# A change to a kernel

A Trainium2 kernel in raw Bass. Each change is traced through the code before it is run; then its result is given, and at the end why.

## The inputs

From the reference program:

~~~python
D_MODEL = 1024
BATCH = 1
SEQ = 2048
DEPTH = 2
DEC_BATCH = 1
DEC_SEQ = 64
PAST_LEN = 2048
F32 = jnp.float32
CHUNK = 64
Q_BLOCK = 128
EPS = 1e-6
N_EVEN = (DEPTH + 1) // 2
N_ODD = DEPTH // 2
H_A = 4
DK_A = 128
DV_A = 128
CONV_W = 4
H_B = 8
Q_LORA = 384
KV_LORA = 256
D_NOPE = 64
D_ROPE = 32
DV_B = 64
ROPE_THETA = 10000.0
H_C = 8
DK_C = 128
DV_C = 128
W_A = H_A * DV_A
W_B = H_B * DV_B
W_C = H_C * DV_C
QKV_A = H_A * (2 * DK_A + DV_A)
IN_E_SPLITS = (QKV_A, H_A, H_A, W_A, Q_LORA, KV_LORA + D_ROPE, W_B)
IN_E = QKV_A + 2 * H_A + W_A + Q_LORA + KV_LORA + D_ROPE + W_B
IN_O = 2 * H_C * DK_C + 2 * W_C
kernel_name = 'hybrid_streaming_gdn_mla_hgrn2_step'
_drawn_inputs = setup_inputs
def setup_inputs(seed: int = 0) -> dict:
    key = jax.random.key(seed)
    ks = jax.random.split(key, 32)
    D = D_MODEL
    def nrm(k, shape, s):
        return jax.random.normal(k, shape, F32) * s
    dt0 = jnp.exp(jax.random.uniform(ks[16], (N_EVEN, H_A), F32, math.log(1e-3), math.log(1e-1)))
    return {
        'x_prompt': nrm(ks[0], (BATCH, SEQ, D), 1.0),
        'x_sample': nrm(ks[1], (DEC_BATCH, DEC_SEQ, D), 1.0),
        'c_prompt': nrm(ks[2], (BATCH, D), 1.0),
        'c_sample': nrm(ks[3], (DEC_BATCH, D), 1.0),
        'cache_ckv': nrm(ks[4], (N_EVEN, DEC_BATCH, PAST_LEN, KV_LORA), 1.0),
        'cache_kr': nrm(ks[5], (N_EVEN, DEC_BATCH, PAST_LEN, D_ROPE), 1.0),
        'state_delta': nrm(ks[6], (N_EVEN, DEC_BATCH, H_A, DK_A, DV_A), 0.1),
        'state_conv': nrm(ks[7], (N_EVEN, DEC_BATCH, CONV_W - 1, QKV_A), 1.0),
        'state_hgrn': nrm(ks[8], (N_ODD, DEC_BATCH, H_C, DK_C, DV_C), 0.1),
        'w_ada': nrm(ks[9], (DEPTH, D, 3 * D), 0.5 * D ** -0.5),
        'b_ada': nrm(ks[10], (DEPTH, 3 * D), 0.01),
        'g_pre': 1.0 + nrm(ks[11], (DEPTH, D), 0.01),
        'g_post': 1.0 + nrm(ks[12], (DEPTH, D), 0.01),
        'w_in_e': nrm(ks[13], (N_EVEN, D, IN_E), D ** -0.5),
        'conv_w': nrm(ks[14], (N_EVEN, CONV_W, QKV_A), CONV_W ** -0.5),
        'a_log': jnp.log(jax.random.uniform(ks[15], (N_EVEN, H_A), F32, 1.0, 16.0)),
        'dt_bias': dt0 + jnp.log(-jnp.expm1(-dt0)),
        'g_norm_a': 1.0 + nrm(ks[17], (N_EVEN, DV_A), 0.01),
        'g_q': 1.0 + nrm(ks[18], (N_EVEN, Q_LORA), 0.01),
        'w_uq': nrm(ks[19], (N_EVEN, Q_LORA, H_B * (D_NOPE + D_ROPE)), Q_LORA ** -0.5),
        'g_kv': 1.0 + nrm(ks[20], (N_EVEN, KV_LORA), 0.01),
        'w_ukv': nrm(ks[21], (N_EVEN, KV_LORA, H_B * (D_NOPE + DV_B)), KV_LORA ** -0.5),
        'w_out_e': nrm(ks[22], (N_EVEN, W_A + W_B, D), (W_A + W_B) ** -0.5),
        'w_in_o': nrm(ks[23], (N_ODD, D, IN_O), D ** -0.5),
        'lb_logits': nrm(ks[24], (DEPTH, H_C * DK_C), 0.1),
        'g_norm_c': 1.0 + nrm(ks[25], (N_ODD, DV_C), 0.01),
        'w_out_o': nrm(ks[26], (N_ODD, W_C, D), W_C ** -0.5),
    }
def setup_inputs(seed=0):
    import zlib
    import numpy as np
    out = dict(_drawn_inputs(seed))
    spreads = {}
    factors = {'cache_ckv': 4.759,
     'cache_kr': 8.0,
     'state_hgrn': 33.696,
     'g_pre': 3.876,
     'g_post': 147.438,
     'g_norm_a': 200.0,
     'g_q': 48.417,
     'g_kv': 32.091,
     'g_norm_c': 200.0,
     'a_log': 2.97}
    for name, (base, spread) in spreads.items():
        noise = np.random.default_rng([zlib.crc32(name.encode()), seed]).standard_normal(out[name].shape)
        drawn = base * np.exp(spread * noise) if base else spread * noise
        out[name] = __import__('jax').numpy.asarray(drawn.astype(out[name].dtype))
    for name, factor in factors.items():
        out[name] = (out[name] * factor).astype(out[name].dtype)
    return out
~~~

## The kernel

This version passes the check below. Parts that the changes do not touch are left out, as marked.

~~~python
from contextlib import ExitStack
import concourse.bass as bass
from concourse import mybir
F32 = mybir.dt.float32
I32 = mybir.dt.int32
ALU = mybir.AluOpType
ACT = mybir.ActivationFunctionType
AX = mybir.AxisListType.X
P = 128
D = 1024
KD = D // P
SEQ = 2048
NT = SEQ // P
TILES = NT + 1
SAMPLE = NT
DEC = 64
CH = 64
# ... lines 18 to 20 left out
QKV = 3 * HA * DK
NCT = QKV // P
HB, NOPE, ROPE, DV = 8, 64, 32, 64
HQ = NOPE + ROPE
QL, KL = 384, 256
IN_E = 3240
HC = 8
IN_O = 4096
# ... lines 29 to 34 stand in the diff
    def __init__(self, eng, sem, per, tile):
        self.eng, self.sem, self.per, self.k = eng, sem, per, 0
        self.base = tile * per
    def did(self, ins):
        ins.then_inc(self.sem, 1)
        self.k += 1
        return self.k
    def need(self, k):
        self.eng.wait_ge(self.sem, self.base + k)
    def link(self, ins):
        self.need(self.did(ins))
    def end(self):
        assert self.k == self.per, self.k
def stage(nc, ctx):
    def sb(name, shape, dt=F32):
        return ctx.enter_context(nc.sbuf_tensor(name, shape, dt))
    def ps(name, shape=(P, 512)):
        return ctx.enter_context(nc.psum_tensor(name, list(shape), F32))
    sems = []
    def sem(name):
        sems.append(nc.alloc_semaphore(name))
        return sems[-1]
# ... lines 57 to 61 left out
def tiles_of(eng, body):
    with eng.Fori(0, NT // 2 - 1) as i:
        body(i * 2, 0, i)
        body(i * 2 + 1, 1, i)
    body(NT - 2, 0, NT // 2 - 1)
    body(NT - 1, 1, NT // 2 - 1)
    body(SAMPLE, 0, NT // 2)
# ... lines 69 to 76 left out
    body(SAMPLE, 0, NT // 2)
def last(t):
# ... lines 79 to 204 stand in the diff
        dve.wait_ge(S["x_in"][p], (i + 1) * 16)
        dve.wait_ge(S["xT"], t * 2)
        dve.tensor_tensor_reduce(xn[:, :], xt[:, p, :], xt[:, p, :], 1.0 / D, EPS,
                                 ALU.mult, ALU.add, ms[:, 0:1]).then_inc(S["x_ms"], 1)
# ... lines 209 to 237 left out
    S["x_in"] = [sem(f"{tag}_x_in0"), sem(f"{tag}_x_in1")]
# ... lines 239 to 243 left out
    dve_norm, pool_norm, _, _, _ = norm_transpose(0, keep, xt, xn, ms, rs, None, None, S)
    return lambda dve: dve_norm(dve, 0, 0, 0), lambda pool: pool_norm(pool, 0)
def in_even(nc, io, keep, scr, w, w_in, norm):
    with ExitStack() as ctx:
        sb, ps, sem = stage(nc, ctx)
# ... lines 249 to 255 left out
        kv = sb("a_kv", [P, KL + ROPE])
        cqn = sb("a_cqn", [P, 2, QL])
        kvn = sb("a_kvn", [P, 2, KL + ROPE])
# ... lines 259 to 268 stand in the diff
        xps = [ps("a_x0"), ps("a_x1")]
# ... lines 270 to 276 stand in the diff
        edge_r, rows_t, rows_out, rows_st = sem("a_edge"), sem("a_rows_t"), sem("a_rows_out"), sem("a_rows_st")
        lat_ms, lat_rs, lat = sem("a_lat_ms"), sem("a_lat_rs"), sem("a_lat")
        link, hist_in, hist_out = sem("a_link"), sem("a_hist_in"), sem("a_hist_out")
        dve_norm, pool_norm, pe_tr, act_hT, dve_hT = norm_transpose(0, keep, xt, xn, ms, rs, hT, xps, S)
        block = ctx.enter_context(nc.Block())
# ... lines 282 to 284 left out
        def _(sp):
            def load(t, p):
                if last(t):
                    sp.dma_start(xt[0:DEC, p, :], io["x_sample"][0]).then_inc(S["x_in"][p], 16)
                else:
                    sp.dma_start(xt[:, p, :], io["x_prompt"][0].rearrange("(t p) d -> t p d", p=P)[t]).then_inc(S["x_in"][p], 16)
                load_rope(t, p)
            def load_rope(t, p):
                sp.dma_start(cs[:, p, :], io["c_rope"][t]).then_inc(cs_in[p], 16)
# ... lines 294 to 301 stand in the diff
                    sp.wait_ge(lat, t)
                    load(t + 1, 1 - p)
                sp.wait_ge(silu_q, t + 1)
                sp.dma_start(scr["qkv"][t], cv[:, p, :, :]).then_inc(stored[p], 16)
                sp.wait_ge(act_out, (t + 1) * OUTS)
                sp.dma_start(scr["z"][t], z[:, p, :]).then_inc(stored[p], 16)
# ... lines 308 to 315 left out
                sp.dma_start(ck, kvn[0:n, p, 0:KL]).then_inc(stored[p], 16)
                sp.dma_start(kr, kvn[0:n, p, KL:KL + ROPE]).then_inc(stored[p], 16)
# ... lines 318 to 323 stand in the diff
                for j in range(3):
                    pool.dma_start(dst[0, 0, j].rearrange("(c p) -> p c", p=P), xp[:, :, at + j], allow_slow_non_contiguous=True).then_inc(cols, 16)
            def step(t, p, i):
                if isinstance(t, int) and t == NT - 1:
# ... lines 328 to 333 left out
                elif last(t):
                    pool.wait_ge(rows_out, 1)
                    pool.dma_start(io["s_conv"][0, 0].rearrange("j (c p) -> (j c) p", p=P), rows3[:, :]).then_inc(rows_st, 16)
                else:
                    pool_norm(pool, t + 1)
# ... lines 339 to 345 stand in the diff
            pool.wait_ge(rows_st, 16)
        @block.scalar
        def _(act):
            def step(t, p, i):
# ... lines 350 to 368 left out
                if last(t):
                    act.wait_ge(rows_t, 1)
                    act.copy(rows3[:, :], xps[0][0:3 * NCT, 0:P]).then_inc(rows_out, 1)
                act.wait_ge(conv, t + 1)
# ... lines 373 to 382 stand in the diff
            def step(t, p, i):
# ... lines 384 to 389 stand in the diff
                        for k in range(KD):
# ... lines 391 to 395 left out
                for g, (a, b) in enumerate(EVEN_GROUPS):
                    dst = bank[2] if g == 3 else bank[3 + g]
                    if g == 2 and last(t):
                        pe.wait_ge(edge_r, 1)
                        pe.transpose(xps[0][0:3 * NCT, 0:P], edge.rearrange("p j c -> p (j c)"), keep["ident"][:, :]).then_inc(rows_t, 1)
                    if g == 2:
# ... lines 402 to 414 stand in the diff
            def step(t, p, i):
                ln = Links(dve, link, 6, t)
# ... lines 417 to 445 left out
                ln.link(dve.tensor_tensor(kvn[:, p, KL:KL + ROPE], rt[:, 0, :], rt[:, 1, :], ALU.add))
                dve.wait_ge(lat_rs, t + 1)
                ln.link(dve.scalar_tensor_tensor(out=kvn[:, p, 0:KL], in0=kv[:, 0:KL], scalar=rs2[:, 1:2], in1=gkv[:, :],
                                                 op0=ALU.mult, op1=ALU.mult))
                dve.scalar_tensor_tensor(out=cqn[:, p, :], in0=cq[:, :], scalar=rs2[:, 0:1], in1=gq[:, :],
# ... lines 451 to 457 stand in the diff
    return ap.unsqueeze(2).to_broadcast([ap.shape[0], ap.shape[1], n])
def over_heads(ap, h):
    return ap.unsqueeze(1).to_broadcast([ap.shape[0], h, ap.shape[1]])
# ... lines 461 to 463 left out
def delta(nc, io, keep, scr, wk, ck, kr, pre_in):
    H = HA
    FIRST, LAST = (0, 1, 2), (3, 4)
    with ExitStack() as ctx:
        sb, ps, sem = stage(nc, ctx)
# ... lines 469 to 492 left out
        z_in, stored = [sem("d_z0"), sem("d_z1")], [sem("d_st0"), sem("d_st1")]
        const_in, ba_in, gn_in, gc_out, state_out, state_in = (sem("d_" + n) for n in ("const", "ba_in", "gn_in", "gc_out", "s_out", "s_in"))
        link = sem("d_link")
        block = ctx.enter_context(nc.Block())
# ... lines 497 to 557 left out
        def _(pool):
            for n in range(5):
                pool.tensor_copy(XI[:, n, :, :], over_heads(keep["ident"][:, :], H))
            pool.tensor_copy(T0[:, :, :], over_heads(keep["ident"][:, :], H))
            pool.tensor_copy(U0[:, :, :], over_heads(keep["ident"][:, :], H)).then_inc(R["ident"], 1)
            for t in STEPS:
                a = t + 3
                if valid(a):
                    pool.wait_ge(R["ssm"], a + 1)
                    pool.tensor_tensor(r8[:, a % 2, :], ss8[:, a % 2, :], keep["mhalf"][:, :], ALU.pow).then_inc(R["r8"], 1)
                if valid(t):
                    pool.wait_ge(R["osm"], t + 1)
                    pool.tensor_tensor(or4[:, :], os4[:, :], keep["mhalf"][:, 0:H], ALU.pow).then_inc(R["or"], 1)
# ... lines 571 to 859 left out
                dve.tensor_scalar(maskD[:, :], keep["strict"][:, :], -1.0, -1.0e4, ALU.add, ALU.mult)
                dve.tensor_scalar(maskE[:, :], keep["cums"][:, :], -1.0, 1.0e4, ALU.add, ALU.mult)
# ... lines 862 to 994 left out
def keys(nc, io, keep, scr, kT, V, wu, wu_in):
    G = 4
    tag = "kp"
    with ExitStack() as ctx:
        sb, ps, sem = stage(nc, ctx)
# ... lines 1000 to 1002 left out
        cT = sb(f"{tag}_cT", [P, 2, 4 * P])
        bT = [ps(f"{tag}_t{i}") for i in range(3)]
        bK = [ps(f"{tag}_k{i}") for i in range(4)]
        w_in = sem(f"{tag}_w_in")
# ... lines 1007 to 1009 left out
        block = ctx.enter_context(nc.Block())
# ... lines 1011 to 1013 left out
        def _(sp):
            sp.wait_ge(zeroed, 1)
            for g in range(4):
                p = g % 2
                if g >= 2:
                    sp.wait_ge(tr, g - 1)
                sp.dma_start(ck[:, p, :, :], ckd[g]).then_inc(in_[p], 16)
                sp.dma_start(kr[:, p, :, NOPE:HQ], krd[g]).then_inc(in_[p], 16)
                if g == 0:
                    for k in range(2):
                        both = io["w_ukv"][0, k * P:(k + 1) * P, :].rearrange("p (h e c) -> e p h c", e=2, c=NOPE)
                        sp.dma_start(wn[:, k, :].rearrange("p (h c) -> p h c", c=NOPE), both[0]).then_inc(w_in, 16)
                        sp.dma_start(wv[:, k, :].rearrange("p (h c) -> p h c", c=DV), both[1]).then_inc(w_in, 16)
        N = 4
        PAIRS = HB // 2
        tiles, rows, width = G, P, G * P
        @block.gpsimd
        def _(pool):
            pool.wait_ge(tr, 2)
            for k in range(3):
                pool.dma_start(wu[:, k, :], io["w_uq"][0, k * P:(k + 1) * P, :]).then_inc(wu_in, 16)
# ... lines 1035 to 1082 left out
        def _(act):
            f, n = drain(act, act.copy, 0, k_a), 0
            for g in range(N):
                act.wait_ge(tr, g + 1)
                if g:
                    act.wait_ge(mmk, n)
                act.copy(cT[:, 0, 0:width], bT[0][:, 0:width])
                act.copy(cT[:, 1, 0:width], bT[1][:, 0:width]).then_inc(tr_out, 1)
                n = f(g, n)
        @block.vector
        def _(dve):
            dve.memset(kr[:, :, :, 0:NOPE], 0.0).then_inc(zeroed, 1)
            f, n = drain(dve, dve.tensor_copy, 1, k_v), 0
            for g in range(N):
                dve.wait_ge(tr, g + 1)
                for half in kT:
                    u = dve.tensor_copy(half[NOPE:HQ, :, g * G * P:g * G * P + width],
                                        bT[2][NOPE:HQ, 0:width].unsqueeze(1).to_broadcast([ROPE, HB // 2, width]))
                u.then_inc(kr_out, 1)
                n = f(g, n)
def attention(nc, io, keep, scr, kT, V, wu, wu_in, w_out, w_out_in):
    tag = "q"
    tiles = list(range(NT))
    PAIRS = HB // 2
    with ExitStack() as ctx:
        sb, ps, sem0 = stage(nc, ctx)
        sem = lambda n: sem0(f"{tag}_{n}")
# ... lines 1110 to 1121 left out
        G = sb(f"{tag}_G", [P, HB * DV])
# ... lines 1123 to 1127 left out
        q_in, z_in, stored = ([sem(n + "0"), sem(n + "1")] for n in ("q_in", "z_in", "st"))
        cqt, cqt_out, qps, qb_out, roped, qbt, qT_out, zero = (sem(n) for n in ("cqt", "cqt_out", "qps", "qb_out", "roped", "qbt", "qT_out", "zero"))
        sc_r, mx_r, exp_r, tr_a, tr_b, pt_a, pt_b, pv_r, oU_r = (
            sem(n) for n in ("scores", "max", "exp", "tr_a", "tr_b", "pt_a", "pt_b", "pv", "oU"))
        parts, rot, sums, inv, g_r, gT, obT_r, init = (
            sem(n) for n in ("parts", "rot", "sums", "inv", "gate", "gateT", "obT", "init"))
        block = ctx.enter_context(nc.Block())
# ... lines 1135 to 1161 left out
        after = lambda z: sizes[z.m + 1] if z.m + 1 < len(sizes) else None
# ... lines 1163 to 1200 left out
        def _(pool):
            for p in range(4):
                u = pool.memset(Pr[0:CH, p, 0:NT * P].rearrange("p (t c) -> p t c", c=P)[:, :, CH:P], 0.0)
            u.then_inc(zero, 1)
# ... lines 1205 to 1335 left out
            def turn(z, j, b):
                act.wait_ge(tr_a, z.turned(j, b))
                w = min(4, z.kt - 4 * b) * P
                act.copy(PT[:, z.turned(j, b) % 2, 0, 0:w], tps[0][:, 0:w]).then_inc(pt_a, 1)
# ... lines 1340 to 1396 left out
            def turn(z, j, b):
                dve.wait_ge(tr_b, z.turned(j, b))
                w = min(4, z.kt - 4 * b) * P
                dve.tensor_copy(PT[:, z.turned(j, b) % 2, 1, 0:w], tps[1][:, 0:w]).then_inc(pt_b, 1)
# ... lines 1401 to 1439 left out
def sampled(nc, io, keep, scr, wk, ck, kr, pre_in):
    PAIRS, N = HB // 2, PAST + DEC
    GROUPS = [(g, 4, P) for g in range(4)] + [(4, 1, DEC)]
    with ExitStack() as ctx:
        sb, ps, sem0 = stage(nc, ctx)
        sem = lambda n: sem0("sl_" + n)
# ... lines 1446 to 1448 left out
        cT, krT = sb("sl_cT", [P, 2, N]), sb("sl_krT", [P, N])
        cqT = sb("sl_cqT", [P, 3, DEC])
        qn, qa, qr = sb("sl_qn", [P, HB, DEC]), sb("sl_qa", [P, 2, HB, DEC]), sb("sl_qr", [P, HB, DEC])
# ... lines 1452 to 1462 left out
        cq_in, wu_in, z_in, cs_in, stored = (sem(n) for n in ("cq_in", "wu_in", "z_in", "cs_in", "stored"))
        wkt, wkt_a, wkt_v, cqt, cqt_out, nope, qn_out, rope, qb_out, rot, roped, zt, zt_out, rt_r, qr_out, absorbed, qa_a, qa_v, init = (
            sem(n) for n in ("wkt", "wkt_a", "wkt_v", "cqt", "cqt_out", "nope", "qn_out", "rope", "qb_out", "rot", "roped", "zt", "zt_out",
                             "rt", "qr_out", "absorbed", "qa_a", "qa_v", "init"))
# ... lines 1467 to 1472 stand in the diff
        heads = lambda ap, n: ap.rearrange("p (h c) -> p h c", h=n)
# ... lines 1474 to 1478 left out
        def _(sp):
            sp.dma_start(cq[0:DEC, :], scr["cq"][SAMPLE][0:DEC, :]).then_inc(cq_in, 16)
            for k in range(3):
                sp.dma_start(wu[:, k, :], io["w_uq"][0, k * P:(k + 1) * P, :]).then_inc(wu_in, 16)
            sp.dma_start(cs[0:DEC, :], io["c_rope"][SAMPLE][0:DEC, :]).then_inc(cs_in, 16)
            sp.dma_start(zb[0:DEC, :], scr["z"][SAMPLE, 0:DEC, 512:1024]).then_inc(z_in, 16)
# ... lines 1485 to 1490 stand in the diff
            def weights():
# ... lines 1492 to 1496 left out
            def latents(g):
                _, n, rows = GROUPS[g]
                at = 2 * (g % 2)
# ... lines 1500 to 1540 left out
            def rope_columns():
                pe.wait_ge(roped, 1)
                pe.wait_ge(zt_out, 1)
                for h in range(HB):
                    mm = pe.transpose(o[0:ROPE, h * DEC:(h + 1) * DEC], qb[0:DEC, h, :], ident[0:DEC, 0:DEC])
# ... lines 1546 to 1551 stand in the diff
                    pe.wait_ge(cT_a, 5)
# ... lines 1553 to 1556 left out
                for k in range(3):
# ... lines 1558 to 1564 stand in the diff
                if n >= 2:
                    pe.wait_ge((pt_a, pt_v)[n % 2], n // 2)
            def turned(j, g):
# ... lines 1568 to 1570 left out
                _, blocks, rows = GROUPS[g]
                for i in range(blocks):
                    at = 512 * g + i * P
                    mm = pe.transpose(t[n % 2][0:rows, i * P:(i + 1) * P], Pr[:, j % 2, at:at + rows], ident[:, :])
                mm.then_inc(tr, 1)
            def products(j, g):
# ... lines 1577 to 1580 left out
                _, blocks, rows = GROUPS[g]
# ... lines 1582 to 1593 left out
            def values(j):
                pe.wait_ge(cxT_r, j + 1)
                for p in range(2):
                    for k in range(2):
                        at = (2 * j + p) * P + NOPE
# ... lines 1599 to 1630 left out
        def turn(eng, copy, a, done):
            def group(j, g):
                n = turn_no(j, g)
                if n % 2 != a:
                    return
                eng.wait_ge(tr, n + 1)
                if j >= 2 and g < 2:
                    eng.wait_ge(pv_r, j - 1)
                _, blocks, rows = GROUPS[g]
                copy(PT[0:rows, j % 2, 4 * g:4 * g + blocks, :], t[a][0:rows, 0:blocks * P].rearrange("p (i t) -> p i t", t=P)).then_inc(done, 1)
            return group
# ... lines 1642 to 1687 left out
        def _(dve):
# ... lines 1689 to 1741 left out
            for j in range(PAIRS):
# ... lines 1743 to 1747 left out
                if j + 1 < PAIRS:
# ... lines 1749 to 1754 stand in the diff
        xt = sb("c_xt", [P, 2, D])
        y = sb("c_y", [P, 2, D])
# ... lines 1757 to 1763 stand in the diff
        block = ctx.enter_context(nc.Block())
        @block.sync
        def _(sp):
# ... lines 1767 to 1775 left out
            def step(t, p, i):
                if not last(t):
                    sp.wait_ge(out, t)
                    load(t + 1, 1 - p)
                if isinstance(t, int) and t == NT - 1:
                    sp.dma_start(norm[0][:, 0, :], scr["x1"][0]).then_inc(norm[4]["x_in"][0], 16)
                sp.wait_ge(out, t + 1)
                sp.dma_start(scr["x1"][t], y[:, p, :]).then_inc(stored[p], 16)
            tiles_of(sp, step)
            sp.wait_ge(stored[0], (TILES + 1) // 2 * 16)
            sp.wait_ge(stored[1], TILES // 2 * 16)
        @block.gpsimd
        def _(pool):
# ... lines 1789 to 1838 stand in the diff
        w = [w_ahead[:, k, :] if k < AHEAD else w_rest[:, k - AHEAD, :] for k in range(KD)]
        xt, xn, ms, rs, S = norm
        hT = sb("e_hT", [P, 2, KD, P])
        r = sb("e_r", [P, 6, D])
# ... lines 1843 to 1848 left out
        bank = [ps(f"e_p{i}") for i in range(4)]
        w_in = [sem(f"e_w_in{j}") for j in range(4)]
# ... lines 1851 to 1854 left out
        block = ctx.enter_context(nc.Block())
# ... lines 1856 to 1858 left out
        def _(sp):
            def load(t, p):
                sp.dma_start(xt[:, p, :], scr["x1"][t]).then_inc(S["x_in"][p], 16)
            for j in range(4):
                cols = slice(j * D, (j + 1) * D)
                for k in range(AHEAD, KD):
                    sp.dma_start(w[k][:, cols], io["w_in_o"][0, k * P:(k + 1) * P, cols]).then_inc(w_in[j], 16)
            def step(t, p, i):
# ... lines 1867 to 1885 left out
        def _(pool):
            def step(t, p, i):
                if not last(t):
                    pool_norm(pool, t + 1)
            tiles_of(pool, step)
# ... lines 1891 to 1963 left out
                    u = dve.tensor_scalar(fg[:, h, :], sg[:, h, :], keep["lb"][:, 1, h:h + 1], keep["lb"][:, 0, h:h + 1], ALU.mult, ALU.add)
# ... lines 1965 to 1996 left out
        sb, ps, sem = stage(nc, ctx)
# ... lines 1998 to 2013 left out
        bank = [ps(f"h_b{i}") for i in range(8)]
# ... lines 2015 to 2018 left out
        q_in, v_in, z_in, stored = ([sem(f"h_{n}0"), sem(f"h_{n}1")] for n in ("q_in", "v_in", "z_in", "st"))
        x_in, gn_in, w_in, gate_in, state_out, state_in, init = (sem("h_" + n) for n in ("x_in", "gn_in", "w_in", "gate_in", "so", "si", "init"))
        block = ctx.enter_context(nc.Block())
# ... lines 2022 to 2093 left out
        def _(pool):
            def close(t, p):
                pool.wait_ge(R["ms"], t + 1)
                pool.tensor_tensor(rs[:, p:p + 1], ms[:, p, 0:1], keep["mhalf"][:, 0:1], ALU.pow).then_inc(R["rs"], 1)
            def step(t, p, i):
                if at_least(t, 0):
                    pool.wait_ge(R["os"], t + 1)
                    pool.tensor_tensor(or8[:, :], os8[:, :], keep["mhalf"][:, :], ALU.pow).then_inc(R["or"], 1)
                if at_least(t, 2):
                    close(t - 2, p)
            steps(step)(pool)
            close(SAMPLE - 1, 1)
            close(SAMPLE, 0)
# ... lines 2107 to 2302 left out
            dve.tensor_copy(IJ[:, 0, :], keep["ident"][:, :])
            dve.tensor_copy(IJ[:, 1, :], keep["ident"][:, ::-1]).then_inc(R["turn"], 1)
# ... lines 2305 to 2308 left out
                dve.tensor_copy(dst[:, 0], blocks(keep["levels"][:, n, :]))
# ... lines 2310 to 2463 left out
def program(nc, io):
    scr = {n: nc.dram_tensor("scr_" + n, list(s), F32, kind="Internal").ap() for n, s in (
        ("qkv", (TILES, P, NCT, P)), ("gc", (TILES * HA, P)), ("z", (TILES, P, D)), ("ba", (TILES, P, 8)), ("gate", (2, 2 * D)), ("cq", (TILES, P, QL)),
        ("oa", (TILES, P, 512)), ("ob", (TILES, P, 512)), ("x1", (TILES, P, D)), ("qkg", (TILES, P, 4 * D)), ("iz", (TILES, P, 2 * D)))}
    with ExitStack() as ctx:
# ... lines 2469 to 2478 stand in the diff
        even.close()
        with ExitStack() as pre:
            sb, _, sem = stage(nc, pre)
            wk, ck, kr, pre_in = sb("pre_wk", [P, 2, HB * P]), sb("pre_ck", [P, TILES, KL]), sb("pre_kr", [P, TILES, ROPE]), sem("pre_in")
# ... lines 2483 to 2485 left out
        sb, _, sem = stage(nc, mid)
# ... lines 2487 to 2495 left out
        with ExitStack() as odd:
            sb, _, sem = stage(nc, odd)
            w_ahead, ahead_in = sb("w_ahead", [P, AHEAD, IN_O]), sem("ahead_in")
            norm = norm_buffers(sb, sem, "e")
# ... lines 2500 to 2512 left out
    same = (a[:, None] // CH) == (a[None, :] // CH)
    levels = np.zeros((P, 6, P), np.float32)
    for n, b in enumerate(LEVELS):
        block = (a[:, None] // (2 * b)) == (a[None, :] // (2 * b))
# ... lines 2517 to 2538 left out
    io = {n: nc.dram_tensor(n, a.shape, F32, kind="ExternalInput").ap() for n, a in arrays.items()}
    for n, s in OUTS:
        io[n] = nc.dram_tensor(n, s, F32, kind="ExternalOutput").ap()
# ... lines 2542 to 2544 left out
~~~

## The check

Each version is built for the chip and then run in the instruction-level simulator with its race detector on. The run must end, and the outputs must be finite and agree with the reference within bounds. A version can fail by a data race, a semaphore race, a deadlock, NaN or inf, wrong values, a read of memory that it has not written, or a refusal by the build. The simulator fills memory that was never written with NaN and refuses most reads of bytes that still belong to an earlier tile.

## Change 1, to the kernel above

~~~diff
--- before.py
+++ after.py
@@ -29,6 +29,7 @@
 LEVELS = (1, 2, 4, 8, 16, 32)
 TOK = QKV
 EVEN_GROUPS = ((1536, 2048), (2048, 2440), (2440, 2728), (2728, 3240))
+EVEN_PARTS = ((0, 512), (512, 1024), (1024, 1536)) + EVEN_GROUPS
 RING = 5
 AHEAD = 6
 class Links:
@@ -79,126 +80,124 @@
     return isinstance(t, int) and t == SAMPLE
 def cond(t):
     return 1 if last(t) else 0
+def ada_products(pe, mrow, scT, w, k):
+    for j in range(6):
+        g = j % 3
+        mm = pe.matmul(mrow[32 * g:32 * g + 2, j // 3, :], scT[:, k, :], w[:, j * 512:(j + 1) * 512], start=k == 0, stop=k == KD - 1)
+    return mm
+def ada_rows(eng_copy, rows, mrow, g):
+    return eng_copy(rows[32 * g:32 * g + 2, :], mrow[32 * g:32 * g + 2, :, :].rearrange("p a b -> p (a b)"))
+def ada_turn(pe, mps, rows, ident):
+    for ct in range(24):
+        j = ct // 4
+        g, at = j % 3, j // 3 * 512 + ct % 4 * P
+        mm = pe.transpose(mps[:, 2 * ct:2 * ct + 2], rows[32 * g:32 * g + 2, at:at + P], ident[32 * g:32 * g + 2, 32 * g:32 * g + 2])
+    return mm
+def ada_columns(dve, ln, keep, md, mps, l):
+    cols = keep["cols"]
+    b, gpre, gpost = cols[:, 16 + 24 * l:40 + 24 * l], cols[:, 64 + 8 * l:72 + 8 * l], cols[:, 80 + 8 * l:88 + 8 * l]
+    ln.link(dve.tensor_tensor(md[:, :, :], mps[:, 0:48].rearrange("p (a b) -> p a b", b=2),
+                              b.unsqueeze(2).to_broadcast([P, 24, 2]), ALU.add))
+    for c in range(2):
+        dve.tensor_scalar(keep["mA"][:, l, c, :], md[:, 8:16, c], 1.0, None, ALU.add)
+        dve.tensor_copy(keep["mB"][:, l, c, :], md[:, 0:8, c])
+        u = dve.tensor_tensor(keep["gg"][:, l, c, :], md[:, 16:24, c], gpost, ALU.mult)
+    ln.link(u)
+    for c in range(2):
+        t = dve.tensor_tensor(keep["mA"][:, l, c, :], keep["mA"][:, l, c, :], gpre, ALU.mult)
+    ln.link(t)
 def modulation(nc, io, keep, w_even, even_in, norm):
     with ExitStack() as ctx:
         sb, ps, sem = stage(nc, ctx)
-        cT = sb("cT", [P, 2, KD])
-        scT = sb("scT", [P, KD, 2])
+        vec, vec2 = sb("vec", [P, P]), sb("vec2", [4 * NCT, P])
         wa = sb("wa", [P, RING, 3 * D])
-        rows = sb("rows", [2, 3 * D])
-        bT = sb("bT", [P, 2, 24])
-        gpre = sb("gpre", [P, 2, KD])
-        gpost = sb("gpost", [P, 2, KD])
-        lb = sb("lbl", [P, 2, KD])
+        rows = sb("rows", [P, 1024])
         lt = sb("lt", [P, 4, KD])
-        md = sb("md", [P, 2, 24, 2])
-        mrow = ps("mrow", [2, 6, 512])
-        mps = ps("mps", [P, 2, 512])
-        consts = sem("m_consts")
-        weights = sem("m_weights")
+        md = sb("md", [P, 24, 2])
+        mrow = ps("mrow", [P, 2, 512])
+        mps = ps("mps")
+        vps, vps2 = ps("vps"), ps("vps2")
+        ident_in, vec_in, gains_in, vec2_in = sem("m_ident"), sem("m_vec"), sem("m_gains"), sem("m_vec2")
         w_in = [sem(f"m_w{k}") for k in range(RING)]
-        rows_out, turned = sem("m_rows_out"), sem("m_turned")
-        silu = sem("m_silu")
-        used = sem("m_used")
-        link = sem("m_link")
-        lexp = sem("m_lexp")
-        lmax = sem("m_lmax")
+        vec_t, vec2_t, silu, used, rows_a, rows_v, turned = (
+            sem("m_" + n) for n in ("vec_t", "vec2_t", "silu", "used", "rows_a", "rows_v", "turned"))
+        link, lexp, lmax = sem("m_link"), sem("m_lexp"), sem("m_lmax")
         dve_first, pool_first = first_norm(keep, norm)
         block = ctx.enter_context(nc.Block())
+        by_rows = lambda ap: ap.rearrange("l (k p) -> (l k) p", p=P)
+        cols = keep["cols"]
         @block.sync
         def _(sp):
-            for j, c in enumerate((io["c_prompt"], io["c_sample"])):
-                sp.dma_start(cT[:, j, :], c.rearrange("a (k p) -> p (a k)", p=P), allow_slow_non_contiguous=True).then_inc(consts, 16)
-            sp.dma_start(keep["ident"][:, :], io["c_ident"]).then_inc(consts, 16)
-            sp.dma_start(keep["cums"][:, :], io["c_cums"]).then_inc(consts, 16)
-            sp.dma_start(keep["blk"][:, :], io["c_blk"]).then_inc(consts, 16)
-            sp.dma_start(keep["low1"][:, :], io["c_low1"]).then_inc(consts, 16)
-            sp.dma_start(keep["strict"][:, :], io["c_strict"]).then_inc(consts, 16)
-            sp.dma_start(keep["levels"][:, :, :], io["c_levels"]).then_inc(consts, 16)
-            for n in range(2 * KD):
-                if n == KD + RING:
-                    sp.dma_start(norm[0][:, 0, :], io["x_prompt"][0, 0:P, :]).then_inc(norm[4]["x_in"][0], 16)
+            sp.dma_start(keep["ident"][:, :], io["c_ident"]).then_inc(ident_in, 16)
+            for at, n in ((0, "c_prompt"), (8, "c_sample")):
+                sp.dma_start(vec[at:at + 8, :], by_rows(io[n])).then_inc(vec_in, 16)
+            sp.dma_start(vec[16:64, :], by_rows(io["b_ada"])).then_inc(vec_in, 16)
+            for n in range(KD):
                 if n >= RING:
                     sp.wait_ge(used, n - RING + 1)
-                sp.dma_start(wa[:, n % RING, :], io["w_ada"][n // KD, n % KD * P:(n % KD + 1) * P, :]).then_inc(w_in[n % RING], 16)
+                sp.dma_start(wa[:, n % RING, :], io["w_ada"][0, n * P:(n + 1) * P, :]).then_inc(w_in[n % RING], 16)
+            sp.dma_start(norm[0][:, 0, :], io["x_prompt"][0, 0:P, :]).then_inc(norm[4]["x_in"][0], 16)
+            for g, (a, b) in enumerate(EVEN_PARTS):
+                sp.dma_start(w_even[:, :, a:b], io["w_in_e"][0].rearrange("(k p) n -> p k n", p=P)[:, :, a:b]).then_inc(even_in[g], 16)
         @block.gpsimd
         def _(pool):
-            for l in range(2):
-                pool.dma_start(gpre[:, l, :], io["g_pre"][l].rearrange("(k p) -> p k", p=P), allow_slow_non_contiguous=True).then_inc(weights, 16)
-                pool.dma_start(gpost[:, l, :], io["g_post"][l].rearrange("(k p) -> p k", p=P), allow_slow_non_contiguous=True).then_inc(weights, 16)
-                pool.dma_start(bT[:, l, :], io["b_ada"][l].rearrange("(k p) -> p k", p=P), allow_slow_non_contiguous=True).then_inc(weights, 16)
-                pool.dma_start(lb[:, l, :], io["lb_logits"][l].rearrange("(k p) -> p k", p=P), allow_slow_non_contiguous=True).then_inc(weights, 16)
+            for at, n in ((64, "g_pre"), (80, "g_post"), (96, "lb_logits")):
+                pool.dma_start(vec[at:at + 16, :], by_rows(io[n])).then_inc(gains_in, 16)
+            pool.dma_start(vec2[:, :], io["conv_w"][0].rearrange("j (c p) -> (j c) p", p=P)).then_inc(vec2_in, 16)
             pool.memset(keep["ones"][:, :], 1.0)
             pool.memset(keep["mhalf"][:, :], -0.5).then_inc(silu, 1)
-            pool.wait_ge(used, KD)
-            for k in range(KD):
-                pool.dma_start(w_even[:, k, :], io["w_in_e"][0, k * P:(k + 1) * P, :]).then_inc(even_in, 16)
             pool_first(pool)
         @block.scalar
         def _(act):
-            act.wait_ge(consts, 8 * 16)
+            act.wait_ge(vec_t, 1)
             for j in range(2):
-                act.activation(scT[:, :, j], cT[:, j, :], ACT.Silu).then_inc(silu, 1)
+                a = act.activation(keep["scT"][:, :, j], vps[:, 8 * j:8 * j + 8], ACT.Silu)
+            a.then_inc(silu, 1)
             act.wait_ge(lmax, 1)
             act.activation(lt[:, 1:3, :], lt[:, 1:3, :], ACT.Exp).then_inc(lexp, 1)
-            for l in range(2):
-                act.wait_ge(used, (l + 1) * KD)
-                if l:
-                    act.wait_ge(turned, 1)
-                act.copy(rows[:, :], mrow[:, :, :].rearrange("p a b -> p (a b)")).then_inc(rows_out, 1)
+            act.wait_ge(used, KD)
+            for g in (0, 2):
+                a = ada_rows(act.copy, rows, mrow, g)
+            a.then_inc(rows_a, 1)
         @block.tensor
         def _(pe):
-            pe.wait_ge(silu, 3)
-            def turn(l):
-                for ct in range(24):
-                    mm = pe.transpose(mps[:, l, 2 * ct:2 * ct + 2], rows[:, ct * P:(ct + 1) * P], keep["ident"][0:2, 0:2])
-                mm.then_inc(turned, 1)
-            for l in range(2):
-                if l:
-                    pe.wait_ge(rows_out, l)
-                for k in range(KD):
-                    n = l * KD + k
-                    pe.wait_ge(w_in[n % RING], (n // RING + 1) * 16)
-                    for j in range(6):
-                        mm = pe.matmul(mrow[:, j, :], scT[:, k, :], wa[:, n % RING, j * 512:(j + 1) * 512], start=k == 0, stop=k == KD - 1)
-                    mm.then_inc(used, 1)
-                    if n == KD:
-                        turn(0)
-            pe.wait_ge(rows_out, 2)
-            turn(1)
+            pe.wait_ge(ident_in, 16)
+            pe.wait_ge(vec_in, 3 * 16)
+            pe.wait_ge(gains_in, 3 * 16)
+            pe.transpose(vps[:, 0:112], vec[0:112, :], keep["ident"][0:112, 0:112]).then_inc(vec_t, 1)
+            pe.wait_ge(vec2_in, 16)
+            pe.transpose(vps2[:, 0:4 * NCT], vec2[:, :], keep["ident"][0:4 * NCT, 0:4 * NCT]).then_inc(vec2_t, 1)
+            pe.wait_ge(silu, 2)
+            for k in range(KD):
+                pe.wait_ge(w_in[k % RING], (k // RING + 1) * 16)
+                ada_products(pe, mrow, keep["scT"], wa[:, k % RING, :], k).then_inc(used, 1)
+            pe.wait_ge(rows_a, 1)
+            pe.wait_ge(rows_v, 1)
+            ada_turn(pe, mps, rows, keep["ident"]).then_inc(turned, 1)
         @block.vector
         def _(dve):
             ln = Links(dve, link, 11, 0)
-            dve.wait_ge(weights, 8 * 16)
-            dve.wait_ge(consts, 8 * 16)
-            ln.link(dve.tensor_tensor(lt[:, 0, :], lb[:, 0, :], lb[:, 1, :], ALU.max))
+            dve.wait_ge(vec2_t, 1)
+            dve.tensor_copy(keep["cw"][:, :], vps2[:, 0:4 * NCT])
+            dve.wait_ge(silu, 2)
+            ln.link(dve.tensor_copy(cols[:, 16:112], vps[:, 16:112]))
+            ln.link(dve.tensor_tensor(lt[:, 0, :], cols[:, 96:104], cols[:, 104:112], ALU.max))
             for l in range(2):
-                t = dve.tensor_tensor(lt[:, 1 + l, :], lb[:, l, :], lt[:, 0, :], ALU.subtract)
+                t = dve.tensor_tensor(lt[:, 1 + l, :], cols[:, 96 + 8 * l:104 + 8 * l], lt[:, 0, :], ALU.subtract)
             t.then_inc(lmax, 1)
             dve.wait_ge(lexp, 1)
             ln.link(dve.tensor_tensor(lt[:, 0, :], lt[:, 1, :], lt[:, 2, :], ALU.add))
             ln.link(dve.reciprocal(lt[:, 3, :], lt[:, 0, :]))
-            ln.link(dve.tensor_tensor(lt[:, 1, :], lt[:, 1, :], lt[:, 3, :], ALU.mult))
+            dve.tensor_tensor(lt[:, 1, :], lt[:, 1, :], lt[:, 3, :], ALU.mult)
             ln.link(dve.tensor_tensor(lt[:, 2, :], lt[:, 2, :], lt[:, 3, :], ALU.mult))
             ln.link(dve.tensor_tensor(lt[:, 2, :], lt[:, 2, :], lt[:, 1, :], ALU.add))
             ln.link(dve.tensor_tensor(keep["lb"][:, 0, :], lt[:, 2, :], lt[:, 1, :], ALU.subtract))
             ln.link(dve.tensor_scalar(keep["lb"][:, 1, :], keep["lb"][:, 0, :], -1.0, 1.0, ALU.mult, ALU.add))
             dve_first(dve)
-            dve.wait_ge(turned, 2)
-            for l in range(2):
-                t = dve.tensor_tensor(md[:, l, :, :], mps[:, l, 0:48].rearrange("p (a b) -> p a b", b=2),
-                                      bT[:, l, :].unsqueeze(2).to_broadcast([P, 24, 2]), ALU.add)
-            ln.link(t)
-            for l in range(2):
-                for c in range(2):
-                    t = dve.tensor_scalar(keep["mA"][:, l, c, :], md[:, l, 8:16, c], 1.0, None, ALU.add)
-                    dve.tensor_copy(keep["mB"][:, l, c, :], md[:, l, 0:8, c])
-                    u = dve.tensor_tensor(keep["gg"][:, l, c, :], md[:, l, 16:24, c], gpost[:, l, :], ALU.mult)
-            ln.link(u)
-            for l in range(2):
-                for c in range(2):
-                    t = dve.tensor_tensor(keep["mA"][:, l, c, :], keep["mA"][:, l, c, :], gpre[:, l, :], ALU.mult)
-            ln.link(t)
+            dve.wait_ge(used, KD)
+            ada_rows(dve.tensor_copy, rows, mrow, 1).then_inc(rows_v, 1)
+            dve.wait_ge(turned, 1)
+            ada_columns(dve, ln, keep, md, mps, 0)
             ln.end()
 def norm_transpose(layer, keep, xt, xn, ms, rs, hT, xps, S):
     def dve_norm(dve, t, p, i):
@@ -259,10 +258,10 @@
         junk = sb("a_junk", [P, QL + KL])
         cs = sb("a_cs", [P, 2, 64])
         rt = sb("a_rt", [P, 2, ROPE])
-        cw = sb("a_cw", [P, 4, NCT])
+        cw = keep["cw"].rearrange("p (j c) -> p j c", j=4)
         gq = sb("a_gq", [P, QL])
         gkv = sb("a_gkv", [P, KL])
-        grow = sb("a_grow", [4 * KD, P])
+        grow = sb("a_grow", [2 * KD, P])
         gate_t, gate_out, gate_st = sem("a_gate_t"), sem("a_gate_out"), sem("a_gate_st")
         ms2 = sb("a_ms2", [P, 2])
         rs2 = sb("a_rs2", [P, 2])
@@ -270,7 +269,7 @@
         bank = [ps(f"a_p{i}") for i in range(6)]
         cs_in = [sem("a_cs_in0"), sem("a_cs_in1")]
         stored = [sem("a_stored0"), sem("a_stored1")]
-        const_in = sem("a_const_in")
+        const_in, delta_in = sem("a_const_in"), sem("a_delta_in")
         proj, act_out, kv_out = sem("a_proj"), sem("a_act_out"), sem("a_kv_out")
         conv, silu_q, hist = sem("a_conv"), sem("a_silu_q"), sem("a_hist")
         edge, rows3 = sb("a_edge", [P, 3, NCT]), sb("a_rows3", [3 * NCT, P])
@@ -294,8 +293,8 @@
             load_rope(0, 0)
             sp.dma_start(gq[:, :], io["g_q"][0:1, :].to_broadcast([P, QL])).then_inc(const_in, 16)
             sp.dma_start(gkv[:, :], io["g_kv"][0:1, :].to_broadcast([P, KL])).then_inc(const_in, 16)
-            for j in range(4):
-                sp.dma_start(cw[:, j, :], io["conv_w"][0, j].rearrange("(c p) -> p c", p=P), allow_slow_non_contiguous=True).then_inc(const_in, 16)
+            for n in ("cums", "blk", "low1", "strict", "levels"):
+                sp.dma_start(keep[n][:], io["c_" + n]).then_inc(delta_in, 16)
             def step(t, p, i):
                 if not last(t):
                     sp.wait_ge(S["xn"], t)
@@ -318,6 +317,7 @@
             tiles_of(sp, step)
             for p in range(2):
                 sp.wait_ge(stored[p], (TILES + 1 - p) // 2 * STORES * 16)
+            sp.wait_ge(delta_in, 5 * 16)
         @block.gpsimd
         def _(pool):
             def conv_rows(dst, at, cols):
@@ -339,7 +339,7 @@
                 pool.wait_ge(lat_ms, t + 1)
                 pool.tensor_tensor(rs2[:, :], ms2[:, :], keep["mhalf"][:, 0:2], ALU.pow).then_inc(lat_rs, 1)
             pool.wait_ge(gate_out, 1)
-            pool.dma_start(scr["gate"].rearrange("l (r p) -> (l r) p", p=P), grow[:, :]).then_inc(gate_st, 16)
+            pool.dma_start(scr["gate"][0].rearrange("(r p) -> r p", p=P), grow[:, :]).then_inc(gate_st, 16)
             tiles_of(pool, step)
             pool.wait_ge(gate_st, 16)
             pool.wait_ge(hist_out, 3 * 16)
@@ -373,10 +373,10 @@
                 act.activation(cv[:, p, :, :], cv[:, p, :, :], ACT.Silu).then_inc(silu_q, 1)
                 act.wait_ge(proj, t * 7 + 7)
                 act.activation(z[:, p, 512:1024], bank[2][:, :], ACT.Silu).then_inc(act_out, 1)
-            act.wait_ge(gate_t, 1)
-            act.copy(grow[:, :], bank[5][0:4 * KD, 0:P]).then_inc(gate_out, 1)
             act.wait_ge(S["xT"], 1)
             act_hT(act, 0, 0)
+            act.wait_ge(gate_t, 1)
+            act.copy(grow[:, :], bank[5][0:2 * KD, 0:P]).then_inc(gate_out, 1)
             tiles_of(act, step)
         @block.tensor
         def _(pe):
@@ -384,6 +384,7 @@
                 pe.wait_ge(S["hT_a"], t + 1)
                 pe.wait_ge(S["hT_v"], t + 1)
                 for g in range(3):
+                    pe.wait_ge(w_in[g], 16)
                     if g == 2:
                         pe.wait_ge(act_out, t * OUTS)
                     for c in range(4 * g, 4 * g + 4):
@@ -402,13 +403,13 @@
                         pe.wait_ge(kv_out, t)
                     if g == 3:
                         pe.wait_ge(act_out, t * OUTS + 3)
+                    pe.wait_ge(w_in[3 + g], 16)
                     for k in range(KD):
                         mm = pe.matmul(dst[:, 0:b - a], hT[:, p, k, :], w[:, k, a:b], start=k == 0, stop=k == KD - 1)
                     mm.then_inc(proj, 1)
-            pe.transpose(bank[5][0:4 * KD, 0:P], keep["gg"].rearrange("p l c k -> p (l c k)"), keep["ident"][:, :]).then_inc(gate_t, 1)
             pe_tr(pe, 0)
+            pe.transpose(bank[5][0:2 * KD, 0:P], keep["gg"][:, 0, :, :].rearrange("p c k -> p (c k)"), keep["ident"][:, :]).then_inc(gate_t, 1)
             pe.wait_ge(gate_out, 1)
-            pe.wait_ge(w_in, 16 * KD)
             tiles_of(pe, step)
         @block.vector
         def _(dve):
@@ -451,7 +452,7 @@
                                          op0=ALU.mult, op1=ALU.mult).then_inc(lat, 1)
                 ln.end()
             dve.memset(xp[:, :, 0:3], 0.0)
-            dve.wait_ge(const_in, 6 * 16)
+            dve.wait_ge(const_in, 2 * 16)
             dve_hT(dve, 0, 0)
             tiles_of(dve, step)
 def bc(ap, n):
@@ -1467,6 +1468,7 @@
         cT_t, cT_a, cT_v = sem("cT_t"), sem("cT_a"), sem("cT_v")
         sc_r, parts, mx_r, exp_r, sums, inv, tr, pt_a, pt_v, pv_r, cx_r, cxT_r, up_r = (
             sem(n) for n in ("scores", "parts", "max", "exp", "sums", "inv", "tr", "pt_a", "pt_v", "pv", "cx", "cxT", "up"))
+        rest = sem("rest")
         block = ctx.enter_context(nc.Block())
         scale = float(HQ) ** -0.5
         width = lambda b: DEC if b == 4 else 512
@@ -1485,6 +1487,12 @@
             sp.wait_ge(pt_v, (tail_no(PAIRS - 1) + 1) // 2)
             sp.dma_start(scr["ob"][SAMPLE], obT.rearrange("p j t -> p (j t)")).then_inc(stored, 16)
             sp.wait_ge(stored, 16)
+        @block.gpsimd
+        def _(pool):
+            for at in range(ROPE, P, ROPE):
+                pool.memset(qr[at:at + ROPE, :, :], 0.0)
+                u = pool.memset(krT[at:at + ROPE, :], 0.0)
+            u.then_inc(rest, 1)
         @block.tensor
         def _(pe):
             ident = keep["ident"]
@@ -1546,6 +1554,7 @@
                 mm.then_inc(rt_r, 1)
             def scores(j, b):
                 if j == 0 and b == 0:
+                    pe.wait_ge(rest, 1)
                     pe.wait_ge(qa_a, 1)
                     pe.wait_ge(qa_v, 1)
                     pe.wait_ge(qr_out, 1)
@@ -1558,7 +1567,7 @@
                     if k < 2:
                         left, right = qa[:, k, 2 * j:2 * j + 2, :], cT[:, k, 512 * b:512 * b + w]
                     else:
-                        left, right = qr[0:ROPE, 2 * j:2 * j + 2, :], krT[0:ROPE, 512 * b:512 * b + w]
+                        left, right = qr[:, 2 * j:2 * j + 2, :], krT[:, 512 * b:512 * b + w]
                     mm = pe.matmul(s[b][:, 0:w], left, right, start=k == 0, stop=k == 2)
                 mm.then_inc(sc_r, 1)
             def bank_free(n):
@@ -1749,6 +1758,7 @@
                     maxima(j + 1)
             tail(PAIRS - 1)
 def close_even(nc, io, keep, scr, w_ahead, ahead_in, w, w_in, norm):
+    ROWS, TURN, COLS, GATE = KD + 1, KD + 2, KD + 3, KD + 4
     with ExitStack() as ctx:
         sb, ps, sem = stage(nc, ctx)
         oc = sb("c_oc", [P, 2, KD, P])
@@ -1757,7 +1767,12 @@
         junk = sb("c_junk", [P, D])
         gB = sb("c_gB", [P, 2, D])
         ms, rs = sb("c_ms", [P, 1]), sb("c_rs", [P, 1])
+        rows, md, grow = sb("c_rows", [P, 1024]), sb("c_md", [P, 24, 2]), sb("c_grow", [2 * KD, P])
         bank = [ps(f"c_b{i}") for i in range(4)]
+        mrow, mps, gps = ps("c_mrow", [P, 2, 512]), ps("c_mps"), ps("c_gps")
+        ada_in = [sem(f"c_ada{k}") for k in range(KD)]
+        used, rows_r, turned, gate_t, gate_r, gate_st, link = (
+            sem("c_" + n) for n in ("used", "rows", "turned", "gate_t", "gate_r", "gate_st", "link"))
         gate_in, mm_r, y_r, ms_r, rs_r, yn, out = (sem("c_" + n) for n in ("gate_in", "mm", "y", "ms", "rs", "yn", "out"))
         in_, stored = [sem("c_in0"), sem("c_in1")], [sem("c_st0"), sem("c_st1")]
         dve_first, pool_first = first_norm(keep, norm)
@@ -1789,50 +1804,84 @@
             def step(t, p, i):
                 pool.wait_ge(ms_r, t + 1)
                 pool.tensor_tensor(rs[:, :], ms[:, :], keep["mhalf"][:, 0:1], ALU.pow).then_inc(rs_r, 1)
+            def ada(k):
+                if k >= AHEAD:
+                    pool.wait_ge(used, k - AHEAD + 1)
+                pool.dma_start(w_ahead[:, k % AHEAD, 0:3 * D], io["w_ada"][1, k * P:(k + 1) * P, :]).then_inc(ada_in[k], 16)
+            ada(0)
             for t in range(TILES):
+                if t + 1 < KD:
+                    ada(t + 1)
                 if last(t):
                     pool_first(pool)
                 step(t, t % 2, t // 2)
-                k = t // 2
-                if t % 2 and k < AHEAD:
+                n = t - KD + 1
+                if 0 <= n < AHEAD:
+                    k = (n + 2) % AHEAD
+                    pool.wait_ge(used, k + AHEAD + 1 if k < 2 else k + 1)
                     pool.dma_start(w_ahead[:, k, :], io["w_in_o"][0, k * P:(k + 1) * P, :]).then_inc(ahead_in, 16)
+                if t == GATE:
+                    pool.wait_ge(gate_r, 1)
+                    pool.dma_start(scr["gate"][1].rearrange("(r p) -> r p", p=P), grow[:, :]).then_inc(gate_st, 16)
+            pool.wait_ge(gate_st, 16)
         @block.scalar
         def _(act):
-            def step(t, p, i):
+            for t in range(TILES):
+                p = t % 2
                 act.wait_ge(mm_r, t + 1)
-                act.wait_ge(stored[p], i * 16)
+                if t >= 2:
+                    act.wait_ge(stored[p], t // 2 * 16)
                 act.copy(y[:, p, 0:512], bank[2 * p][:, :])
                 act.copy(y[:, p, 512:D], bank[2 * p + 1][:, :]).then_inc(y_r, 1)
-            tiles_of(act, step)
+                if t == ROWS - 1:
+                    act.wait_ge(used, KD)
+                    for g in range(3):
+                        a = ada_rows(act.copy, rows, mrow, g)
+                    a.then_inc(rows_r, 1)
+                if t == GATE - 1:
+                    act.wait_ge(gate_t, 1)
+                    act.copy(grow[:, :], gps[0:2 * KD, 0:P]).then_inc(gate_r, 1)
         @block.tensor
         def _(pe):
             pe.wait_ge(w_in, KD // 2 * 16)
-            def step(t, p, i):
-                pe.wait_ge(in_[p], (i + 1) * 48)
-                if p or isinstance(t, int):
+            for t in range(TILES):
+                p = t % 2
+                pe.wait_ge(in_[p], (t // 2 + 1) * 48)
+                if t >= 2:
                     pe.wait_ge(y_r, t - 1)
-                else:
-                    pe.wait_ge(y_r, t)
                 for j in range(2):
                     for k in range(KD):
                         mm = pe.matmul(bank[2 * p + j][:, :], oc[:, p, k, :], w[:, k, j * 512:(j + 1) * 512], start=k == 0, stop=k == KD - 1)
                 mm.then_inc(mm_r, 1)
-            tiles_of(pe, step)
+                if 0 < t <= KD:
+                    pe.wait_ge(ada_in[t - 1], 16)
+                    ada_products(pe, mrow, keep["scT"], w_ahead[:, (t - 1) % AHEAD, :], t - 1).then_inc(used, 1)
+                if t == TURN - 1:
+                    pe.wait_ge(rows_r, 1)
+                    ada_turn(pe, mps, rows, keep["ident"]).then_inc(turned, 1)
+                if t == GATE - 1:
+                    pe.wait_ge(link, 3)
+                    pe.transpose(gps[0:2 * KD, 0:P], keep["gg"][:, 1, :, :].rearrange("p c k -> p (c k)"), keep["ident"][:, :]).then_inc(gate_t, 1)
         @block.vector
         def _(dve):
+            ln = Links(dve, link, 3, 0)
             dve.wait_ge(gate_in, 16)
-            def step(t, p, i):
+            for t in range(TILES):
+                p = t % 2
                 if last(t):
                     dve_first(dve)
                 dve.wait_ge(y_r, t + 1)
                 dve.tensor_tensor_reduce(junk[:, :], y[:, p, :], y[:, p, :], 1.0 / D, EPS, ALU.mult, ALU.add, ms[:, :]).then_inc(ms_r, 1)
                 dve.wait_ge(rs_r, t + 1)
-                dve.wait_ge(in_[p], (i + 1) * 48)
+                dve.wait_ge(in_[p], (t // 2 + 1) * 48)
                 dve.scalar_tensor_tensor(out=y[:, p, :], in0=y[:, p, :], scalar=rs[:, 0:1], in1=gB[:, cond(t), :],
                                          op0=ALU.mult, op1=ALU.mult).then_inc(yn, 1)
                 dve.wait_ge(yn, t + 1)
                 dve.tensor_tensor(y[:, p, :], y[:, p, :], xt[:, p, :], ALU.add).then_inc(out, 1)
-            tiles_of(dve, step)
+                if t == COLS - 1:
+                    dve.wait_ge(turned, 1)
+                    ada_columns(dve, ln, keep, md, mps, 1)
+            ln.end()
 def in_odd(nc, io, keep, scr, w_ahead, ahead_in, w_rest, norm):
     with ExitStack() as ctx:
         sb, ps, sem = stage(nc, ctx)
@@ -2469,10 +2518,10 @@
         keep = {n: ctx.enter_context(nc.sbuf_tensor("k_" + n, list(s), F32)) for n, s in (
             ("ident", (P, P)), ("cums", (P, P)), ("strict", (P, P)), ("blk", (P, P)), ("low1", (P, P)),
             ("levels", (P, 6, P)), ("ones", (P, P)), ("mhalf", (P, 8)), ("lb", (P, 2, KD)),
-            ("mA", (P, 2, 2, KD)), ("mB", (P, 2, 2, KD)), ("gg", (P, 2, 2, KD)))}
+            ("mA", (P, 2, 2, KD)), ("mB", (P, 2, 2, KD)), ("gg", (P, 2, 2, KD)), ("cols", (P, 112)), ("cw", (P, 4 * NCT)), ("scT", (P, KD, 2)))}
         even = ExitStack()
         sb, _, sem = stage(nc, even)
-        w_even, even_in = sb("w_even", [P, KD, IN_E]), sem("even_in")
+        w_even, even_in = sb("w_even", [P, KD, IN_E]), [sem(f"even_in{g}") for g in range(len(EVEN_PARTS))]
         norm = norm_buffers(sb, sem, "a")
         modulation(nc, io, keep, w_even, even_in, norm)
         in_even(nc, io, keep, scr, w_even, even_in, norm)
~~~

### Trace

1. Hunks in order.
   - `EVEN_PARTS`: seven column ranges.
   - Ada helpers: `mrow`, `rows`, `mps`, `md`, `cols`.
   - `modulation`: `vec`, `vec2`, layer 0 only, new semaphores, `w_even` loaded by sp in seven parts.
   - `in_even`: `cw` from `keep`, `grow` of 16 rows, `delta_in`, gate 0 after the first hT, waits on `w_in[g]`.
   - `sampled`: Pool zeroes rows 32 to 127 of `qr` and `krT`, semaphore `rest`, K=128 in the third product.
   - `close_even`: layer 1 ada products through `w_ahead`, loops unrolled, four more PSUM banks.
   - `program`: `cols`, `cw`, `scT`, list `even_in`.

2. Is `vec` fully written before its transpose? c_prompt fills rows 0-7, c_sample 8-15, b_ada 2*24=48 rows 16-63, then three 16-row loads fill 64-111. PE waits `ident_in` 16, `vec_in` 48 and `gains_in` 48, then reads `vec[0:112, :]`. `vec2` has 4*12=48 rows, waited by `vec2_in`. Only `cols[:, 16:112]` is copied and only 16 and up is read. Bias starts at 16+24l, gains at 64+8l and 80+8l, logits at 96 and 104. All match.

3. Waits in `modulation`. `silu` gets one from Pool and one from ACT; both waits are for 2, so both increments are needed. ACT reads `vps` and DVE reads it only after `silu` 2; DVE's `vps2` is another bank. SP at n=5,6,7 waits `used` 1,2,3, and `w_in[k % RING]` is awaited at 16, then 32 for k=5..7. Links: cols, max, add, reciprocal, mult, add, subtract, tensor_scalar make 8; `ada_columns` adds 3, giving 11. The unlinked `lt[:, 1, :]` multiply shares no written bytes with the next one. It is followed by a linked one on the same in-order engine before its reader.

4. The removed `pool.wait_ge(used, KD)` used to stand between the `mhalf` memset and `pool_first`. Can Pool read `mhalf` early? `pool_first` needs the mean square, whose increment on `x_ms` comes from `dve_first`. DVE reaches that only past `dve.wait_ge(silu, 2)`, which needs the memset's increment. `close` and `step` elsewhere show that Pool's pow waits for the mean square; the body of `pool_norm` itself is left out. The order holds through DVE.

5. `ada_products`: j=0..5 give partitions 0, 32, 64 in bank 0, then the same in bank 1. Six groups are open together, each started at k=0. The Trainium skill's PSUM page says that a starting matmul clears bits per bank and 32-partition quadrant. Each group has its own pair, so nothing is cleared under another. Start partitions 0, 32, 64 are legal column tiles.

6. ACT reads quadrants 0 and 2 of `mrow` while DVE reads quadrant 1 of the same banks. The same page calls different quadrants of one bank free of collision. PE has finished by `used` 8. No conflict.

7. `ada_turn`: ct=0 has g=0, at=0; ct=4 has g=1, at=0; ct=12 has j=3, g=0, at=512; ct=23 has j=5, g=2, at=896. These are the right 128 columns, and ident's 2x2 diagonal block shares the row start. However, all 24 transposes write one bank, `mps`, from row tiles 0, 32 and 64. The skill's PSUM page warns that different row tiles must not write one bank at once, and nothing but the PE queue stands between ct=3 and ct=4. On the chip this is a real hazard. Whether the simulator's detector models two PE writes this way the code does not show; the outputs are disjoint columns, nothing accumulates, and PE matmuls complete in program order. It stays as a risk, not a finding.

8. `in_even`. The w parts: c in 4g..4g+3 covers 512g to 512g+512, awaited by `w_in[g]`; the four groups await `w_in[3 + g]`. The seven parts cover 0 to 3240 without a gap. `const_in` now counts 2. PE does `pe_tr(pe, 0)`, the gate transpose, then waits `gate_out`; ACT waits `xT`, copies, then waits `gate_t`. The orders agree. `cw` is written in modulation as j*12+c, matching `(j c)` with j=4. The five constants are awaited at 80 by SP before the stage ends; their printed readers are in later stages.

9. `sampled`. `range(32, 128, 32)` gives 32, 64, 96 for both buffers, all 2112 columns of `krT`. PE waits `rest` before the first score. Is the last memset's increment enough? Each Q7 core takes Pool instructions in its own order, and completion needs all eight, so earlier memsets are done. Rows 0 to 31 are those the old product read. The extra rows add 0*0.

10. `close_even`, `w_ahead` ring. Pool issues ada(0), then ada(t+1) for t=0..6. ada(6) at t=5 waits `used` 1, ada(7) at t=6 waits 2. From t=7 to 12, k is 2,3,4,5,0,1 with waits 3,4,5,6,7,8. Slot 0 held products 0 and 6, so 7 is right; slot 1 needs 8. `ahead_in` still totals 96. Its in_odd wait is left out; the old shared semaphore already had unordered DMAs.

11. Deadlock in `close_even`? PE at t=8 finishes product 7, `used`=8. ACT at t=8 copies y, waits 8, emits `rows_r`. PE at t=9 waits it and turns. DVE at t=10 waits `turned`; its three links let PE at t=11 transpose `gg`. DVE t=10 needs `y_r` 11, from ACT t=10, which needs `mm_r` 11 from PE t=10: already passed. ACT at t=11 copies y first, then waits `gate_t`. Pool at t=12 does its pow before waiting `gate_r`. No cycle.

12. Bank reuse: PE at t=2 waits `y_r` 1, at t=16 waits 15, matching the copy of tile t-2. ACT at t=16 waits `stored[0]` 128, eight stores. PSUM is 4+2+1+1=8 banks. `scr["gate"][1]` gets rows c*8+k, the old layout, and Pool waits `gate_st`. The reader of the gate table in this stage is left out; `gB` holds two conditions, the size of one layer.

13. Space: `close_even` prints w_ahead 98304, about 33 KB of w, 32768 in oc, xt, y and gB, and about 9 KB more; below the 208 KiB limit with norm and keep. `keep` grows by 704 bytes in every stage; the other totals cannot be formed.

14. No certain fault emerges. The riskiest new access is the `w_ahead` slot reused by `w_in_o`, closed by `pool.wait_ge(used, k + AHEAD + 1 if k < 2 else k + 1)`. The remaining doubt is step 7's row tiles in one bank, then unseen space. The forecast is a pass.

Verdict before the run: it passes the check (chance of passing: 71 in 100).

### Result

The version failed with a data race.

~~~text
PsumBankConflict: PSUM bank conflict (core 0): PE WRITE(mps) and the earlier PE WRITE(mps) both use PSUM bank 2, partitions 0-31, and nothing orders them: the earlier instruction is PE instruction #54 and engine PE is only synchronized with PE instructions through #50. PSUM collision: two Tensor Engine matmuls from different row tiles (stationary operands at SBUF partitions 0 and 32, tiling mode 32x128) write the same PSUM bank quadrant (partitions 0-127 and 0-127) without ordering. The PE array runs different row tiles of one tiling mode concurrently; on trn2 this is NRT error 1004 (PSUM_COLLISION) at 4 or more fp32 columns per matmul and silently wrong sums at 1-2 columns.
Prior Instruction I-165 :  PE Matmult out=[dt.float32@mps_set+6:[[512, 128], [1, 2]]] in=[dt.float32@k_ident_set:[[128, 2], [1, 2]], dt.float32@rows_set+384:[[1024, 2], [1, 128]]] start_tensor_calc=True stop_tensor_calc=True is_transpose=True tile_size=(32, 128) tile_position=(0, 0) 
Current Instruction I-166 :  PE Matmult out=[dt.float32@mps_set+8:[[512, 128], [1, 2]]] in=[dt.float32@k_ident_set+4128:[[128, 2], [1, 2]], dt.float32@rows_set+32768:[[1024, 2], [1, 128]]] start_tensor_calc=True stop_tensor_calc=True is_transpose=True tile_size=(32, 128) tile_position=(32, 0) 
~~~

## Trying a fix

Step 7 named this fault: I-165 is ct=3 from partition 0, `mps` columns 6-7; I-166 is ct=4 from partition 32, columns 8-9. A repair must complete one row tile before the next starts. Grouping by `g` needs two waits, no extra bank, and mends both callers.

~~~diff
--- before.py
+++ after.py
@@ -88,10 +88,13 @@
 def ada_rows(eng_copy, rows, mrow, g):
     return eng_copy(rows[32 * g:32 * g + 2, :], mrow[32 * g:32 * g + 2, :, :].rearrange("p a b -> p (a b)"))
-def ada_turn(pe, mps, rows, ident):
-    for ct in range(24):
-        j = ct // 4
-        g, at = j % 3, j // 3 * 512 + ct % 4 * P
-        mm = pe.transpose(mps[:, 2 * ct:2 * ct + 2], rows[32 * g:32 * g + 2, at:at + P], ident[32 * g:32 * g + 2, 32 * g:32 * g + 2])
-    return mm
+def ada_turn(pe, mps, rows, ident, turned):
+    for g in range(3):
+        if g:
+            pe.wait_ge(turned, g)
+        for j in (g, g + 3):
+            for c in range(4):
+                ct, at = 4 * j + c, j // 3 * 512 + c * P
+                mm = pe.transpose(mps[:, 2 * ct:2 * ct + 2], rows[32 * g:32 * g + 2, at:at + P], ident[32 * g:32 * g + 2, 32 * g:32 * g + 2])
+        mm.then_inc(turned, 1)
 def ada_columns(dve, ln, keep, md, mps, l):
     cols = keep["cols"]
@@ -174,5 +177,5 @@
             pe.wait_ge(rows_a, 1)
             pe.wait_ge(rows_v, 1)
-            ada_turn(pe, mps, rows, keep["ident"]).then_inc(turned, 1)
+            ada_turn(pe, mps, rows, keep["ident"], turned)
         @block.vector
         def _(dve):
@@ -197,5 +200,5 @@
             dve.wait_ge(used, KD)
             ada_rows(dve.tensor_copy, rows, mrow, 1).then_inc(rows_v, 1)
-            dve.wait_ge(turned, 1)
+            dve.wait_ge(turned, 3)
             ada_columns(dve, ln, keep, md, mps, 0)
             ln.end()
@@ -1859,5 +1862,5 @@
                 if t == TURN - 1:
                     pe.wait_ge(rows_r, 1)
-                    ada_turn(pe, mps, rows, keep["ident"]).then_inc(turned, 1)
+                    ada_turn(pe, mps, rows, keep["ident"], turned)
                 if t == GATE - 1:
                     pe.wait_ge(link, 3)
@@ -1880,5 +1883,5 @@
                 dve.tensor_tensor(y[:, p, :], y[:, p, :], xt[:, p, :], ALU.add).then_inc(out, 1)
                 if t == COLS - 1:
-                    dve.wait_ge(turned, 1)
+                    dve.wait_ge(turned, 3)
                     ada_columns(dve, ln, keep, md, mps, 1)
             ln.end()
~~~

Each group of eight transposes ends in an increment of `turned`; the PE waits for 1 and 2 before changing row tile, and DVE reads `mps` only at 3. All 24 column pairs keep their places. No memory is added, and no wait depends on later work. The remaining risk is a second fault in `in_even`, `sampled` or `close_even`, which the run had not reached. A pass is the likelier result. Chance of passing: 77 in 100.

The patched version passed the check.

The pass confirms the cure: each row tile's transposes complete before the next row tile writes `mps`, in both callers, and DVE reads only at `turned` 3. The try's "must complete one row tile before the next starts" is too strong: a bank for each row tile would also remove the conflict, though `close_even` already declares eight banks. The pass covers the whole program in the simulator; the patched version was not run on a chip.

## Why change 1 failed

The deciding rule is in the message and in the Trainium skill's PSUM page: TensorE writes from different row tiles of one tiling mode into one bank and quadrant can collide unless software orders them, and disjoint columns do not help. Before the change `rows` had only two partitions, so every transpose in `turn` read partitions 0 and 1 and stayed in one row tile; the queue's order was then enough.

A chip is likely harmed: the page and the message give silently wrong sums at 1 to 2 columns, the width used here, and error 1004 from 4.

The trace in hindsight. Step 7 found the place and cited the warning, but called it "a risk, not a finding". It excused the pair because "the outputs are disjoint columns, nothing accumulates, and PE matmuls complete in program order". The PSUM page makes the bank and quadrant the unit, and completion in order does not stop concurrent writes. The check fails a version for a data race, and the result counts this bank conflict as one.

Step 14 then wrote "No certain fault emerges" and ranked the `w_ahead` reuse above it. The same helper is called in `close_even` with `c_mps`, so the fault stood there too; step 7 did not say so, and the patched version mends both.

Step 5 is right: within each bank of `mrow` the three products differ in column tile, and all contract over the full 128 partitions, so sharing the bank is allowed. The trace did not contrast this with step 7.

To carry over. When small TensorE operands are moved to start partitions 32, 64 or 96, work out the row tile of each matmul or transpose from its SBUF start and size, and treat two with different row tiles of one tiling mode and one PSUM bank quadrant as a conflict, even with disjoint columns, unless software orders them, as with a semaphore wait.
